# A change to a kernel

A Trainium2 kernel in raw Bass. Each change is traced through the code before it is run; then its result is given, and at the end why.

## The inputs

From the reference program:

~~~python
D_MODEL = 1024
BATCH = 1
SEQ = 256
DEPTH = 2
EPS = 1e-6
D_FF = 2816
CONV_WIDTH = 4
D_RG = D_MODEL // 2
RG_BLOCKS = 8
RG_C = 8.0
ML_HEADS = 4
D_ML = D_MODEL // 2
ML_HEAD_DIM = D_ML // ML_HEADS
ML_CHUNK = 128
D_AB_IN = 2 * D_RG + 4 * D_ML + 2 * ML_HEADS
NSA_HEADS = 16
NSA_GROUPS = 4
NSA_HEAD_DIM = 64
NSA_KV = NSA_GROUPS * NSA_HEAD_DIM
NSA_WIDTH = NSA_HEADS * NSA_HEAD_DIM
CMP_BLOCK = 32
CMP_STRIDE = 16
CMP_HIDDEN = 256
SEL_BLOCK = 64
SEL_TOPN = 8
WINDOW = 256
NSA_QBLOCK = 64
NSA_BRANCHES = 3
D_NSA_IN = NSA_WIDTH + 6 * NSA_KV + NSA_BRANCHES * NSA_HEADS
FORCED_SCORE = 1e6
N_EVEN = (DEPTH + 1) // 2
N_ODD = DEPTH // 2
DEPTH_2 = 1
CTX_LEN = 256
GRID_W = 64
POOL_WINDOWS = (2, 4, 8, 16)
POOL_WIDTH = D_MODEL // 2
POOL_GROUP = POOL_WIDTH // len(POOL_WINDOWS)
RET_HEADS = 4
RET_DK = 128
RET_DV = 256
RET_CHUNK = 128
ROPE_BASE = 10000.0
QK_WIDTH = RET_HEADS * RET_DK
V_WIDTH = RET_HEADS * RET_DV
OFF_POOL = 0
OFF_Q = OFF_POOL + POOL_WIDTH
def setup_inputs(seed=0):
    out = dict(first_inputs(seed))
    for name, value in second_inputs(seed + 1).items():
        if name != "x":
            out[name + "_2"] = value
    return out
def setup_inputs(seed=0):
    import zlib
    import numpy as np
    out = dict(_drawn_inputs(seed))
    spreads = {}
    factors = {'rg_b_r': 27.541,
     'rg_b_i': 8.0,
     'ml_conv_b': 5.144,
     'ml_b_i': 64.0,
     'nsa_pe_k': 8.0,
     'nsa_k_b1': 39.263,
     'nsa_v_b1': 7.943,
     'nsa_b_gate': 4.309,
     'norm_mix_g_2': 7.103,
     'norm_ffn_g_2': 36.376,
     'pool_scale_2': 3.134,
     'ret_norm_g_2': 24.036,
     'final_g_2': 7.757}
    for name, (base, spread) in spreads.items():
        noise = np.random.default_rng([zlib.crc32(name.encode()), seed]).standard_normal(out[name].shape)
        drawn = base * np.exp(spread * noise) if base else spread * noise
        out[name] = __import__('jax').numpy.asarray(drawn.astype(out[name].dtype))
    for name, factor in factors.items():
        out[name] = (out[name] * factor).astype(out[name].dtype)
    return out
~~~

## The kernel

This version passes the check below. Parts that the changes do not touch are left out, as marked.

~~~python
import concourse.bass as bass
from concourse import mybir
import numpy as np
from contextlib import ExitStack
F32 = mybir.dt.float32
F32R = mybir.dt.float32r
F16 = mybir.dt.float16
U32 = mybir.dt.uint32
ALU = mybir.AluOpType
ACT = mybir.ActivationFunctionType
AX = mybir.AxisListType
P = 128
T = 256
# ... lines 14 to 23 left out
CONV = 4
# ... lines 25 to 27 left out
N_CMP = (T - CMP_BLOCK) // CMP_STRIDE + 1
# ... lines 29 to 53 left out
        self.sem, self.base = sem, 0
    def at(self, n):
        return self.sem, n + self.base
class Chain:
    def __init__(self, eng, signal):
        self.eng, self.counter = eng, signal
    def __call__(self, ins):
        self.counter.base += 1
        ins.then_inc(self.counter.sem, 1)
# ... lines 63 to 65 left out
        self.nc, self.tag, self.at, self.end = nc, tag, start, end
# ... lines 67 to 78 left out
class Modulation:
    def __init__(self, kernel):
        self.k = kernel
        self.at = kernel.ring_end + 80384
# ... lines 83 to 88 left out
        self.rows, self.spill = work("rows", 2 * D), work("spill", D)
        self.late = [Arena(kernel.nc, f"modlate{kb}", kernel.ring_end + 1024 * kb, kernel.ring_end + 1024 * (kb + 4))("w", D)
                     for kb in (52, 65, 69, 73)]
        self.late_rows = Arena(kernel.nc, "modlaterows", kernel.ring_end + 48 * 1024, kernel.ring_end + 52 * 1024)("rows", D)
# ... lines 93 to 100 left out
    def cond_rows(self, part):
        return self.late_rows if part == "2B" else self.rows
    def load_rows(self, sp, part):
        rows = self.cond_rows(part)
        if COLUMNS[part][0]:
            sp.wait_ge(*self.summed.at(self.sums(COLUMNS[part][0])))
        sp.dma_start(rows, self.k.dram["cond_rows"][:, 0:rows.shape[1]].partition_broadcast(P).rearrange("p a d -> p (a d)")
                     ).then_inc(self.rows_here.sem, 16)
    def make_rows(self, act, part):
        at = list(COLUMNS).index(part) + 1
# ... lines 111 to 118 left out
    def column(self, dve, n, part):
        rows = self.cond_rows(part)
# ... lines 121 to 123 left out
        for s in range(2 if n < BOTH else 1):
            self.k.nc.vector.tensor_tensor_reduce(self.spill if n < BOTH and s == 0 else self.place(n), self.place(n),
                                                  rows[:, s * D:(s + 1) * D], 1.0, 0.0, ALU.mult, ALU.add,
# ... lines 127 to 152 left out
class Context:
    def __init__(self, kernel):
# ... lines 155 to 158 left out
        self.rows = work("in", TT * D).rearrange("p (t d) -> p t d", t=TT)
# ... lines 160 to 162 left out
        work.at = kernel.ring_end + 80 * 1024
# ... lines 164 to 173 left out
    def sync(self, sp):
        sp.wait_ge(*self.k.added.at(KD))
        sp.dma_start(self.rows, self.k.dram["ctx"].rearrange("(t p) d -> p t d", p=P)).then_inc(self.here.sem, 16)
# ... lines 177 to 181 left out
    def scalar_rows(self, act):
        s_ = self.k.nc.scalar
        act.wait_ge(*self.here.at(16 * 7))
        for t in range(TT):
            s_.activation(self.scaled_rows[:, t, :], self.rows[:, t, :], ACT.Square, accum_out=self.ss[:, t:t + 1]
                          ).then_inc(self.squared.sem, 1)
        act.wait_ge(*self.squared.at(TT))
        s_.activation(self.ss, self.ss, ACT.Sqrt, scale=1.0 / D, bias=self.k.eps).then_inc(self.var.sem, 1)
        act.wait_ge(*self.var.at(2))
        s_.activation(self.scaled_rows[:, 1, :], self.rows[:, 1, :], ACT.Copy, scale=self.ss[:, 1:2]).then_inc(self.scaled.sem, 1)
    def vector_rows(self, dve):
# ... lines 193 to 206 left out
        v_.tensor_scalar(self.scaled_rows[:, 0, :], self.rows[:, 0, :], self.ss[:, 0:1], None, ALU.mult).then_inc(self.scaled.sem, 1)
    def tensor(self, pe):
        pe.wait_ge(*self.scaled.at(TT))
        for k in range(KD):
            for t in range(TT):
                last = self.k.nc.tensor.transpose(self.k.psum[k // 2][:, (k % 2) * T + t * P:(k % 2) * T + (t + 1) * P],
                                                  self.scaled_rows[:, t, k * P:(k + 1) * P], self.k.ident)
# ... lines 214 to 239 left out
class Kernel:
    def __init__(self, nc, dram, out):
# ... lines 242 to 253 left out
        self.ident = keep("ident", P)
# ... lines 255 to 267 left out
        self.first, self.tiles = 0, 0
# ... lines 269 to 308 left out
    def counters(self, *names):
        return [self.counter(n) for n in names]
# ... lines 311 to 313 left out
        at = (n - N_TILES + 4) % RAW * TILE
        return self.raw[:, at:at + TILE]
    def parts(self, n):
        at = (self.highs(n) - (N_TILES - len(WHOLE)) + 1) % SPLIT * TILE
# ... lines 318 to 345 left out
    def make_high(self, act, n, loop=0):
# ... lines 347 to 352 left out
        cut = slice(0, self.width(n))
        self.nc.scalar.activation(self.parts(n)[0][:, cut], self.raw_slot(n)[:, cut], ACT.Copy).then_inc(self.high_done.sem, 1)
    def make_lows(self, pool, used_end):
        end = min(used_end + SPLIT, self.first + self.tiles)
        def low(n, loop=0):
# ... lines 358 to 366 left out
            for at, done in ((0, self.low_begun), (middle, self.low_done)):
                cut = slice(at, at + middle)
# ... lines 369 to 405 left out
    def product(self, out, stationary, moving, start, stop):
        (sh, sl), (mh, ml) = stationary, moving
        mm = self.nc.tensor.matmul
        mm(out, sh, mh, start=start, stop=False)
        mm(out, sh, ml, start=False, stop=False)
        return mm(out, sl, mh, start=False, stop=stop)
# ... lines 412 to 464 left out
    def banked_squares_act(self, act, sq):
        act.wait_ge(*self.xlow.at(KD))
        for b in range(KD // 2):
            ins = self.nc.scalar.activation(sq[:, 2 * b:2 * b + 2, :], self.banked(b), ACT.Square)
        ins.then_inc(self.squared.sem, 1)
# ... lines 470 to 490 left out
    def columns_pe(self, pe, bank, turned):
        pe.wait_ge(*self.root.at(1))
        for t in range(TT):
            last = self.nc.tensor.transpose(self.psum[bank][:, t * P:(t + 1) * P], self.R[:, t * P:(t + 1) * P], self.ident)
# ... lines 495 to 516 left out
    def cols_product(self, pe, g0, tile, actT, kn, b0, ready=None, done=None, banks=None):
        done = done or self.product_done
        for i in range(kn // 2):
# ... lines 520 to 522 left out
            for j in range(KD):
                if banks and i == j % 2 == 0:
                    pe.wait_ge(*banks(j // 2))
                for kk in range(2):
                    at = kk * D + j * P
                    last = self.mm(self.psum[b0 + j // 2][:, (j % 2) * T:(j % 2 + 1) * T],
                                   self.cut(w, slice(None), slice(at, at + P)), self.cut(actT, slice(None), 2 * i + kk),
# ... lines 530 to 535 left out
    def start(self):
        nc, ps = self.nc, self.psum
# ... lines 538 to 544 left out
        def _(sp):
            sp.dma_start(x_in[:, :, 0:512], x[:, :, 0:512]).then_inc(left.sem, 16)
            sp.dma_start(x_in[:, :, 512:], x[:, :, 512:]).then_inc(right.sem, 16)
            sp.dma_start(self.ident, self.dram["ident"]).then_inc(here.sem, 16)
            sp.dma_start(self.gains, self.dram["gains"].rearrange("p (n k) -> p n k", k=KD)).then_inc(here.sem, 16)
            tile = self.dram["stream"][0:1].rearrange("a p n -> p (a n)")
            for k in range(4):
                at = slice(k * 512, (k + 1) * 512)
# ... lines 553 to 563 left out
        def _(pe):
# ... lines 565 to 569 left out
            for b in range(KD // 2):
                if b == 2:
                    pe.wait_ge(*right.at(16))
                for k in (2 * b, 2 * b + 1):
                    for t in range(TT):
                        last = nc.tensor.transpose(ps[4 + b][:, (k % 2) * T + t * P:(k % 2) * T + (t + 1) * P],
                                                   x_in[:, t, k * P:(k + 1) * P], self.ident)
# ... lines 577 to 580 left out
    def ffn(self, g0, gain, part, beside=None, skip=0, early=None):
        nc, ps = self.nc, self.psum
        v_, s_ = nc.vector, nc.scalar
# ... lines 584 to 599 left out
        columns = lambda i: COLUMNS[part][each * (i - i0):each * (i - i0 + 1)] if i >= i0 else ()
# ... lines 601 to 604 left out
        bank = lambda i, up: ps[2 * (i % 2) + up]
# ... lines 606 to 631 left out
        def _(pe):
            def gate_up(i, second, loop):
# ... lines 634 to 638 left out
                for k in range(4):
# ... lines 640 to 651 left out
                    for c in range(4):
                        at = slice(k * 512 + c * P, k * 512 + (c + 1) * P)
# ... lines 654 to 656 left out
            def down(i, loop, start, stop):
# ... lines 658 to 661 left out
                for j in range(KD):
                    for f in range(2):
                        at = slice(f * D + j * P, f * D + (j + 1) * P)
# ... lines 665 to 694 left out
        def _(act):
            if first:
                for b in range(2):
                    self.spread_act(act, gain, (2 * b, 2 * b + 1))
                    for k in (2 * b, 2 * b + 1):
                        act.wait_ge(*(self.first_in[k] if k < 3 else self.loaded[0]).at(16))
                        at = slice(k * 512, (k + 1) * 512)
# ... lines 702 to 704 left out
                for i in (1, 2):
                    act.wait_ge(*self.loaded[i].at(16))
                    for k in range(4):
                        at = slice(k * 512, (k + 1) * 512)
# ... lines 709 to 746 left out
        def _(dve):
            if first:
                high, low = self.parts(g0)
                for b in range(2):
                    self.sum_dve(dve, b)
                    self.low_dve(dve, b, gain)
                    for k in (2 * b, 2 * b + 1):
                        at = slice(k * 512, (k + 1) * 512)
# ... lines 755 to 763 left out
                for i in (1, 2):
                    high, low = self.parts(g0 + i)
                    for k in range(4):
                        at = slice(k * 512, (k + 1) * 512)
# ... lines 768 to 820 left out
    def mm(self, out, lhsT, rhs, start, stop):
        if isinstance(lhsT, (tuple, list)):
            ins = self.product(out, lhsT, rhs, start, stop)
        else:
            ins = self.nc.tensor.matmul(out, lhsT, rhs, start=start, stop=stop)
        if self.owed:
            self.owed -= 1
            ins.then_inc(self.released.sem, 1)
        return ins
# ... lines 830 to 834 left out
    def settle(self, ins):
        if self.owed:
            self.owed -= 1
            ins.then_inc(self.released.sem, 1)
    def stationary_cols(self, out, w, c, actT, fresh=None, rest=None):
        for k in range(KD):
# ... lines 841 to 844 left out
            last = self.mm(out, self.cut(w, slice(None), slice(k * 256 + c * P, k * 256 + (c + 1) * P)),
                           self.cut(actT, slice(None), k), k == 0, k == KD - 1)
        return last
    def moving_cols(self, pe, outs, g0, tile, actT, done, last_use=True, fresh=None, between=None):
        for k in range(KD):
# ... lines 850 to 853 left out
            w = self.cut(self.ring_tile(pe, g0, tile + k // 4, k % 4 < 2), slice(None), slice((k % 4) * 512, (k % 4 + 1) * 512))
            for t in range(TT):
                last = self.mm(outs[t], self.cut(actT, slice(None), k, slice(t * P, (t + 1) * P)), w, k == 0, k == KD - 1)
# ... lines 857 to 860 left out
    def rows_product(self, pe, g0, tile, actT, kn, banks, done):
        for k in range(kn):
            w = self.ring_tile(pe, g0, tile + k // 2)
            for t in range(TT):
                for half in range(2):
                    at = (k % 2) * D + half * 512
                    last = self.mm(self.psum[banks[2 * t + half]][:, :],
                                   self.cut(actT, slice(None), k, slice(t * P, (t + 1) * P)),
                                   self.cut(w, slice(None), slice(at, at + 512)), k == 0, k == kn - 1)
# ... lines 870 to 892 left out
        s_, y = self.nc.scalar, self.lam_work[0]
# ... lines 894 to 922 left out
    def ab(self):
        nc, ps, G = self.nc, self.psum, G_AB
        v_, s_ = nc.vector, nc.scalar
# ... lines 926 to 935 left out
        work.at = self.constants_end
# ... lines 937 to 952 left out
        def over(name, at, n, parts=P, dt=F32):
# ... lines 954 to 966 left out
        done, freed, tapped, conv, z, ifs, rows, silus, gelu = self.counters(
# ... lines 968 to 977 left out
        bank = lambda n: ps[BANK[n]]
# ... lines 979 to 1002 left out
        def _(pe):
# ... lines 1004 to 1011 left out
            def rows_half(n, half, between={}):
# ... lines 1013 to 1015 left out
                for k in range(4 * half, 4 * half + 4):
# ... lines 1017 to 1019 left out
                    for t in range(TT):
                        last = self.mm(bank(n + t)[:, :], self.cut(self.xT, slice(None), k, slice(t * P, (t + 1) * P)),
                                       self.cut(w, slice(None), slice((k % 4) * 512, (k % 4 + 1) * 512)), k == 0, k == KD - 1)
# ... lines 1023 to 1035 left out
            def out_tile(i):
                w = self.ring_tile(pe, G, AB_OUT[i])
                for j in range(KD):
                    for kk in range(2):
                        at = kk * D + j * P
                        k = 2 * i + kk
                        last = self.mm(ps[4 + j // 2][:, (j % 2) * T:(j % 2 + 1) * T], self.cut(w, slice(None), slice(at, at + P)),
# ... lines 1043 to 1052 left out
            for k in range(KD):
                last = self.mm(ps[5][0:36, 0:T], self.cut(wif_parts, slice(None), k), self.cut(self.xT, slice(None), k),
# ... lines 1055 to 1070 left out
            for p in range(4):
# ... lines 1072 to 1074 left out
                for i in range(2):
                    c = 2 * (p % 2) + i
                    last = self.mm(ps[GB[p]][:, i * T:(i + 1) * T], self.cut(w, slice(None), slice((4 * (p // 2) + c) * P,
                                   (4 * (p // 2) + c + 1) * P)), self.cut(xc_parts, slice(None), c), True, True)
# ... lines 1079 to 1084 left out
            for n, rw in enumerate((al, mn)):
                for t in range(TT):
                    last = nc.tensor.transpose(ps[5][:, 8 * n + 4 * t:8 * n + 4 * t + 4], rw[:, t * P:(t + 1) * P], self.ident[0:4, 0:4])
# ... lines 1088 to 1121 left out
            for c in range(4):
                for t in range(TT):
                    last = nc.tensor.transpose(ps[c // 2][:, (c % 2) * T + t * P:(c % 2) * T + (t + 1) * P],
                                               xs[:, t, c * P:(c + 1) * P], self.ident)
# ... lines 1126 to 1132 left out
        def _(act):
# ... lines 1134 to 1148 left out
            for n, row in enumerate((ir, fr)):
                act.wait_ge(*rows.at(n + 1))
# ... lines 1151 to 1167 left out
            for p in range(4):
                act.wait_ge(*gates.at(p + 1))
                for i in range(2):
                    c = 2 * (p % 2) + i
                    ins = s_.activation((r, ig)[p // 2][:, c, :], pair(p)[:, i, :], ACT.Sigmoid, bias=cols[:, p // 2, c:c + 1])
                ins.then_inc(sig.sem, 1)
# ... lines 1174 to 1238 left out
        def _(dve):
# ... lines 1240 to 1250 left out
            def convolve(n):
# ... lines 1252 to 1254 left out
                for j in range(1, CONV):
                    ins = v_.scalar_tensor_tensor(acc if j < CONV - 1 else dst, src[:, j:j + T], taps[:, n, j:j + 1], acc,
                                                  ALU.mult, ALU.add)
                    if j < CONV - 1:
                        link(ins)
                ins.then_inc(conv.sem, 1)
# ... lines 1261 to 1269 left out
            for n, row in enumerate((ir, fr)):
                at = 32 * n
                v_.tensor_tensor(row, ps[5][at:at + 4, 0:T], self.R[at:at + 4, :], ALU.mult).then_inc(rows.sem, 1)
# ... lines 1273 to 1304 left out
            for b in range(2):
                ins = v_.scalar_tensor_tensor(u[:, 2 * b:2 * b + 2, :], u[:, 2 * b:2 * b + 2, :], 1.0, tanh[b],
                                              ALU.add, ALU.mult)
            ins.then_inc(u2.sem, 1)
# ... lines 1309 to 1342 left out
            for t in (1, 0):
                for h in range(4):
                    ins = v_.scalar_tensor_tensor(xs[:, t, h * P:(h + 1) * P], bank(18 + t)[:, h * P:(h + 1) * P],
                                                  rt[:, 4 * t + h:4 * t + h + 1], Hn[:, t, h, 0:128], ALU.mult, ALU.mult)
                ins.then_inc(n3.sem, 1)
# ... lines 1348 to 1371 left out
    def nsa(self):
        nc, ps, G = self.nc, self.psum, G_NSA
        v_, s_ = nc.vector, nc.scalar
# ... lines 1375 to 1379 left out
        qT = work("qT", 8 * T).rearrange("p (c t) -> p c t", c=8)
        kT = [work(f"kT{i}", 2 * T).rearrange("p (c t) -> p c t", c=2) for i in range(2)]
        work.at = self.nsa_small_end
        cneg = work("cneg", 32).rearrange("p (t n) -> p t n", t=TT)
        grow = work("grow", T, parts=48)
        X = [work(f"cmpX{i}", 2 * T).rearrange("p (g u) -> p g u", g=4) for i in range(2)]
# ... lines 1386 to 1392 left out
        kbd = work("kbd", 64).rearrange("p (a b n) -> p a b n", a=2, b=2)
        Vbd = work("Vbd", 2 * 512).rearrange("p (a h d) -> p a h d", a=2, h=8)
        Sc = work("Sc", TT * 256).rearrange("p (t h n) -> p t h n", t=TT, h=16)
        cs = work("cs", 96)
        cPT = work("cPT", 512).rearrange("p (a t) -> p a t", a=2)
        SB = [work(f"SB{i}", 768).rearrange("p (b n) -> p b n", b=2) for i in range(4)]
        PT = [work(f"PT{i}", 768).rearrange("p (b n) -> p b n", b=2) for i in range(2)]
        nm = [work(f"nm{i}", 4) for i in range(4)]
        sums = [work(f"sums{i}", 4) for i in range(4)]
        coef = [work(f"coef{i}", 4) for i in range(4)]
        gw_parts = tuple(work(f"gw{n}", 384, dt=F32R).rearrange("p (k n) -> p k n", k=KD) for n in ("high", "low"))
        grows, gturn, done, fd, z, gsplit, gsum, gated, turned_r, made_r, vdone, vready = self.counters(
            "nsa_gate_rows", "nsa_gates_turned", "nsa_done", "nsa_freed", "nsa_zero", "nsa_gw", "nsa_gates", "nsa_gates_ready",
            "nsa_root_turned", "nsa_root_column", "nsa_v", "nsa_v_ready")
        hdone, hrows, hturn, hready, c2, kready, c4, vbd, cscore, cexp, cpt, cpte, mxs, csum, repl = self.counters(
            "cm_hidden", "cm_rows", "cm_rows_turned", "cm_gelu", "cm_k2", "cm_k", "cm_R", "cm_vbd",
            "cm_scores", "cm_exp", "cm_turned", "cm_PT", "cm_max", "cm_scaled", "cm_repl")
        (sscaled,) = self.counters("at_scaled_dve")
# ... lines 1411 to 1417 stand in the diff
        bank = lambda n: ps[BANK[n]]
        before = lambda n: max([m for m in range(n) if BANK[m] == BANK[n]], default=-1)
        steps = [(c, br) for c in range(8) for br in range(2)]
        NS = len(steps)
        @self.block.sync
        def _(sp):
            self.loads(sp, G + 18)
        @self.block.gpsimd
        def _(pool):
            g_ = nc.gpsimd
            pool.wait_ge(*self.added.at(KD))
            self.clear_retired()
# ... lines 1430 to 1433 left out
            g_.memset(kbd.rearrange("p a b n -> p (a b n)"), 0.0).then_inc(z.sem, 1)
            self.make_lows(pool, G + 2)
            pool.wait_ge(*small.at(16 * 9))
            for i in range(2):
                pool.wait_ge(*fd.at(2 * i + 2))
                for m in range(2):
                    at = pe_[:, 16 * i + 8 * m:16 * i + 8 * m + 8].unsqueeze(1).to_broadcast([P, 64, 8])
                    g_.tensor_tensor(XP[i][m][:, 0:64, :], X[i].rearrange("p g (n j) -> p (g n) j", j=8), at, ALU.add
                                     ).then_inc(positions.sem, 1)
            self.make_lows(pool, G + 12)
            for n in range(NS):
                pool.wait_ge(*scoef.at(n + 1))
                for b, t, cut in ((0, 0, slice(0, P)), (0, 1, slice(P, 384)), (1, 0, slice(0, P))):
# ... lines 1447 to 1451 left out
        def _(pe):
            def project(n):
                if before(n) >= 0:
                    pe.wait_ge(*fd.at(before(n) + 1))
                w = self.ring_tile(pe, G, TILE_OF[n // 2], n % 2 == 0)
                self.stationary_cols(bank(n)[:, 0:T], w, n % 2, self.xT, pe if n == 0 else None,
                                     lambda: self.ring_tile(pe, G, TILE_OF[n // 2])).then_inc(done.sem, 1)
                if n % 2:
                    self.give_back(TILE_OF[n // 2])
            def hidden():
                for jj in range(16):
                    for i in range(2):
# ... lines 1464 to 1466 left out
                        last = self.mm(ps[5][64 * i:64 * i + 64, 0:256], blk, w[:, at:at + 256], jj == 0, jj == 15)
# ... lines 1468 to 1471 left out
            for n in range(8):
                project(n)
# ... lines 1474 to 1479 left out
            project(8)
            project(9)
            pe.wait_ge(*made_r.at(1))
            pe.wait_ge(*gsplit.at(2))
            for k in range(KD):
                last = self.mm(ps[4][0:48, 0:T], self.cut(gw_parts, slice(None), k), self.cut(self.xT, slice(None), k),
# ... lines 1486 to 1489 left out
            pe.wait_ge(*positions.at(4))
            hidden()
            project(10)
            pe.wait_ge(*grows.at(1))
            for t in range(TT):
                last = nc.tensor.transpose(ps[4][:, T + t * 48:T + (t + 1) * 48], grow[:, t * P:(t + 1) * P], self.ident[0:48, 0:48])
            last.then_inc(gturn.sem, 1)
            pe.wait_ge(*fd.at(7))
            pe.wait_ge(*hrows.at(1))
            for hc in range(2):
                last = nc.tensor.transpose(ps[7][:, hc * P:(hc + 1) * P], hrow[:, hc * P:(hc + 1) * P], self.ident)
            last.then_inc(hturn.sem, 1)
            project(11)
            pe.wait_ge(*hready.at(1))
            pe.wait_ge(*fd.at(6))
            for hc in range(2):
                last = self.mm(ps[6][:, 256:320], w2[:, hc, 0:128], hid[0][:, hc, :, :].rearrange("p g n -> p (g n)"),
                               hc == 0, hc == 1)
            last.then_inc(c2.sem, 1)
# ... lines 1509 to 1521 stand in the diff
                for hc in range(2):
                    rep = hidR[:, a, hc, :, :].rearrange("p r n -> p (r n)")
                    last = self.mm(ps[6][:, a * 64:(a + 1) * 64], rep, w2[:, hc, 128:192], hc == 0, hc == 1)
            last.then_inc(c4.sem, 1)
            project(15)
            def scores(n):
                c, br = steps[n]
                if n:
                    pe.wait_ge(*masked.at(n))
                else:
                    pe.wait_ge(*fd.at(16))
                    pe.wait_ge(*csum.at(1))
                for t in range(TT):
                    for b in range(2):
                        rows = slice(64 * b, 64 * b + 64)
                        last = nc.tensor.matmul(ps[4 + b][:, 0:P] if t == 0 else ps[4 + b][:, P:384],
                                                qT[rows, c, t * P:(t + 1) * P], kT[br][rows, c // 4, 0:(t + 1) * P],
                                                start=True, stop=True)
                last.then_inc(sco.sem, 1)
            def compressed_turn():
                pe.wait_ge(*csum.at(1))
                pe.wait_ge(*hready.at(2))
                for a in range(2):
                    for t in range(TT):
                        last = nc.tensor.transpose(ps[7][:, (2 * a + t) * P:(2 * a + t + 1) * P],
                                                   Sc[:, t, 8 * a:8 * a + 8, :].rearrange("p h n -> p (h n)"), self.ident)
# ... lines 1548 to 1551 left out
            def turn(n):
                pe.wait_ge(*sscale.at(n + 1))
                pe.wait_ge(*sscaled.at(n + 1))
                if n:
                    pe.wait_ge(*spa.at(n))
                    pe.wait_ge(*spd.at(n))
                else:
                    pe.wait_ge(*cpte.at(1))
                    pe.wait_ge(*vbd.at(2))
                for b in range(2):
                    for j in range(3):
# ... lines 1563 to 1577 stand in the diff
                    for b in range(2):
                        col = br * 256 + (2 * (c // 4) + b) * 64
                        last = nc.tensor.matmul(o[64 * b:64 * b + 64, t * P:T], vv[:, t, col:col + 64],
                                                PT[n % 2][:, b, 0:T] if t == 0 else PT[n % 2][:, b, T:384],
                                                start=False, stop=True, skip_group_check=True)
                last.then_inc(spv.sem, 1)
            for n in range(3, NS + 4):
                if n < NS:
# ... lines 1586 to 1591 stand in the diff
        @self.block.scalar
        def _(act):
            self.spread_act(act, gain)
            act.wait_ge(*small.at(16 * 9))
            s_.activation(gw_parts[0], gw, ACT.Copy).then_inc(gsplit.sem, 1)
            self.make_high(act, G + 2)
            self.banked_squares_act(act, sq)
            self.make_high(act, G + 3)
            self.root_act(act, 4)
            for n in (4, 9, 10):
                self.make_high(act, G + n)
# ... lines 1603 to 1609 left out
            for i in range(2):
                for hc in range(2):
                    at = P * hc + 64 * i
                    ins = s_.activation(hid[i][:, hc, :, 0:N_CMP],
                                        ps[7][:, at:at + 64].rearrange("p (g n) -> p g n", g=4)[:, :, 0:N_CMP],
                                        ACT.Gelu_apprx_tanh, bias=b1[:, 2 * i + hc:2 * i + hc + 1])
                ins.then_inc(hready.sem, 1)
            self.make_high(act, G + 11)
            act.wait_ge(*c2.at(1))
            for b in range(2):
                half = slice(64 * b, 64 * b + 64)
                s_.activation(kbd[half, :, b, :], ps[6][half, 256:320].rearrange("p (a b n) -> p a b n", a=2, b=2)[:, :, b, :],
                              ACT.Copy).then_inc(kready.sem, 1)
            act.wait_ge(*hready.at(2))
# ... lines 1624 to 1629 stand in the diff
            act.wait_ge(*mxs.at(1))
            s_.activation(ps[5][:, :], ps[5][:, :], ACT.Exp, scale=SC).then_inc(cexp.sem, 1)
            self.make_high(act, G + 13)
            self.make_high(act, G + 14)
            def exps(n):
                act.wait_ge(*masked.at(n + 1))
                if n >= 4:
                    act.wait_ge(*scoef.at(n - 3))
                for b in range(2):
                    for t, cut in enumerate((slice(0, P), slice(P, 384))):
                        w = SB[n % 4][:, b, cut]
# ... lines 1641 to 1646 left out
            s_.activation(cPT.rearrange("p a t -> p (a t)"), ps[7][:, :], ACT.Copy).then_inc(cpte.sem, 1)
            exps(2)
            act.wait_ge(*made_r.at(1))
            for t in range(TT):
                act.wait_ge(*vdone.at(t + 1))
                s_.activation(vv[:, t, :], ps[1 + t][:, :], ACT.Copy, scale=self.rcol[:, t:t + 1]).then_inc(vready.sem, 1)
# ... lines 1653 to 1672 left out
        def _(dve):
# ... lines 1674 to 1681 left out
            def unit(n):
                dve.wait_ge(*done.at(n + 1))
                b = bank(n)
                if n < 4:
                    for h in range(2):
                        rows = slice(64 * h, 64 * h + 64)
                        for odd in range(2):
                            ins = v_.tensor_tensor(X[n // 2][64 * odd:64 * odd + 64, 2 * (n % 2) + h, :], b[rows, odd:T:2],
                                                   self.R[rows, odd:T:2], ALU.mult)
                else:
                    o = qT[:, n - 4, :] if n < 12 else kT[(n - 12) // 2][:, n % 2, :]
                    ins = v_.tensor_tensor(o, b[:, 0:T], self.R, ALU.mult)
                ins.then_inc(fd.sem, 1)
# ... lines 1695 to 1703 left out
            for t in range(TT):
                ins = v_.scalar_tensor_tensor(gates[:, t, :, :].rearrange("p h b -> p (h b)"), ps[4][:, T + t * 48:T + (t + 1) * 48],
                                              self.rcol[:, t:t + 1], gb, ALU.mult, ALU.add)
            ins.then_inc(gated.sem, 1)
# ... lines 1708 to 1734 left out
            v_.tensor_tensor(Sc.rearrange("p t h n -> p (t h) n"), flat, co.unsqueeze(2).to_broadcast([P, 32, 16]), ALU.mult
# ... lines 1736 to 1739 left out
            for a in range(2):
                v_.tensor_tensor(Vbd[:, a, :, :], ps[6][:, a * 64:(a + 1) * 64].unsqueeze(1).to_broadcast([P, 8, 64]),
                                 blocks.unsqueeze(2).to_broadcast([P, 8, 64]), ALU.mult).then_inc(vbd.sem, 1)
            def coefs(n):
                c, br = steps[n]
# ... lines 1745 to 1749 left out
                v_.tensor_tensor(o, o, gates[:, :, 2 * c:2 * c + 2, 1 + br], ALU.mult).then_inc(scoef.sem, 1)
# ... lines 1751 to 1758 left out
            for n in range(NS + 3):
                if n < NS:
# ... lines 1761 to 1764 left out
                    for b in range(2):
                        for t, cut in enumerate((slice(0, P), slice(P, 384))):
# ... lines 1767 to 1800 left out
    def settle_pace(self, out):
        square = self.ident.bitcast(F16)[:, 0:P]
        for _ in range(2):
            self.nc.tensor.matmul(out, square, square, start=True, stop=True)
    def gate_row(self, part, banks):
        for k in range(KD):
            last = self.nc.tensor.matmul(self.psum[banks[k // 4]][:, (k % 4) * P:(k % 4 + 1) * P],
                                         self.modT[:, 8 * part + k, 0:1].to_broadcast([P, P]), self.ident,
                                         start=True, stop=True)
        return last
    def second(self):
        nc, ps, G = self.nc, self.psum, G_SECOND
        v_, s_ = nc.vector, nc.scalar
        self.begin_stage()
        KS = RET_DK ** -0.5
        c = self.context
        def at(name, kb, cols, dt=F32):
            return Arena(nc, f"mix2_{name}", self.ring_end + 1024 * kb - 64 * (kb >= 16), self.keep)(name, cols, dt=dt)
# ... lines 1819 to 1822 left out
        rows_ = at("rows", 12, 512).rearrange("p (s t) -> p s t", s=2)
# ... lines 1824 to 1842 left out
        S = at("S", 72, 2048).rearrange("p (s h e) -> p s h e", s=2, h=4)
# ... lines 1844 to 1852 left out
        both, shaped, lgy, lge, lgr = self.counters("s2_root_both", "s2_shaped", "s2_lgy", "s2_lge", "s2_lg")
# ... lines 1854 to 1874 left out
        def _(pe):
# ... lines 1876 to 1894 left out
            def scores(h):
# ... lines 1896 to 1899 left out
                for m in range(TT):
                    last = self.mm(ps[4 + h % 2][:, m * T:(m + 1) * T], qkT[:, 4 + h, m * P:(m + 1) * P], qkT[:, h, :], True, True)
                last.then_inc(sc_.sem, 1)
            def retained(h):
# ... lines 1904 to 1909 left out
                for t in range(TT):
                    o = ps[6 + h % 2][:, t * T:(t + 1) * T]
                    for m in range(TT):
                        self.mm(o, PTb[:, h % 2, m, t * P:(t + 1) * P], vn[:, m, h * 256:(h + 1) * 256], m == 0, False)
                    for s in range(2):
                        last = self.mm(o, qd[:, s, h, t * P:(t + 1) * P], S[:, s, h, :], False, s == 1)
# ... lines 1916 to 1922 left out
            for s in range(2):
                for h in range(4):
                    pe.wait_ge(*kw.at(8 * s + 2 * h + 2))
                    for t in range(TT):
                        last = self.mm(ps[4 + 2 * s + h // 2][:, (h % 2) * T:(h % 2 + 1) * T], kcw[:, s, h, t, :],
# ... lines 1928 to 1933 left out
            for n in range(2):
                for h in range(4):
                    for t in range(TT):
                        last = nc.tensor.transpose(ps[4 + 2 * n + h // 2][:, (h % 2) * T + t * P:(h % 2) * T + (t + 1) * P],
                                                   qkn[:, t, n * 512 + h * P:n * 512 + (h + 1) * P], self.ident)
# ... lines 1939 to 1958 left out
            for g in range(4):
                for s in range(TT):
                    last = self.mm(ps[4 + g // 2][:, (g % 2) * T:(g % 2 + 1) * T], pn[:, s, g * P:(g + 1) * P],
# ... lines 1962 to 1969 left out
            for g in range(4):
                last = self.mm(ps[6 + g // 2][:, (g % 2) * T:(g % 2 + 1) * T], w[:, g * P:(g + 1) * P], dT[:, g, :], True, True)
# ... lines 1972 to 1976 left out
            for k in range(KD):
                if k in (4, 6):
                    pe.wait_ge(*plow.at(k - 2))
                for t in range(TT):
                    last = nc.tensor.transpose(ps[4 + k // 2][:, (k % 2) * T + t * P:(k % 2) * T + (t + 1) * P],
                                               yflat[:, t, k * P:(k + 1) * P], self.ident)
# ... lines 1983 to 1996 left out
        def _(act):
# ... lines 1998 to 2000 left out
            def evict(n):
                v, b, who = units[n]
                for t in range(TT):
                    act.wait_ge(*done.at(2 * n + t + 1))
                    src, half = ps[(2 * n + t) % 4][:, :], slice(((b + 1) % 2) * 512, ((b + 1) % 2) * 512 + 512)
                    if b == 0:
                        ins = s_.activation(pn[:, t, :], src, ACT.Copy)
                    elif b == 1:
                        ins = s_.activation(qkn[:, t, 0:512], src, ACT.Copy)
                    elif b == 2:
                        ins = s_.activation(kc[:, t, :] if who == "c" else qkn[:, t, 512:], src, ACT.Copy, scale=KS)
                    else:
                        ins = s_.activation((vc if who == "c" else vn)[:, t, half], src, ACT.Copy)
                    ins.then_inc(freed.sem, 1)
# ... lines 2015 to 2023 left out
            for k in range(KD):
                ins = s_.activation(sq2[:, k, :], self.x[:, k, :], ACT.Square, scale=self.gains[:, 8, k:k + 1])
            ins.then_inc(self.squared.sem, 1)
# ... lines 2027 to 2133 left out
        def _(dve):
# ... lines 2135 to 2173 left out
            for t in range(TT):
# ... lines 2175 to 2181 left out
                ins = v_.tensor_tensor(hi, rc_, rd_, ALU.add)
                if t == 0:
                    link(ins)
            ins.then_inc(roped.sem, 2)
# ... lines 2186 to 2268 left out
    def peer(self):
        nc, ps, G, mod = self.nc, self.psum, G_PEER, self.modulation
        v_, s_, g_ = nc.vector, nc.scalar, nc.gpsimd
# ... lines 2272 to 2291 left out
        A = Arena(nc, "peerA", a_at, self.keep)("A", N * T).rearrange("p (n t) -> p n t", t=T)
        last_tile = Arena(nc, "peerL", a_at, self.keep)("last", 2 * D, dt=F32R).rearrange("p (s n) -> p s n", s=2)
        halves_of = lambda m, part: last_tile[:, part, :] if m == 2 * N - 1 else (high, low)[part][:, m % 2, :]
        at = lambda name, kb, cols: Arena(nc, f"peerT_{name}", self.ring_end + 1024 * kb - 64 * (kb >= 16), self.keep)(name, cols)
        keys = at("keys", 0, TILE)
        mod.rows = [at(f"row{i}", 8 + 2 * i, 512) for i in range(2)]
# ... lines 2298 to 2300 left out
        qT = at("qT", 16, 16 * T).rearrange("p (c t) -> p c t", c=16)
# ... lines 2302 to 2333 left out
        PIECES = [(0, slice(0, 512)), (0, slice(512, 1024)), (1, slice(0, 512)), (1, slice(512, 768)), (1, slice(768, 1024))]
# ... lines 2335 to 2345 left out
        def _(sp):
# ... lines 2347 to 2352 left out
            for m in range(2 * N):
                if m >= 3:
                    sp.wait_ge(*made_low.at(2 * (m - 3) + 2))
                half = slice(0, D) if m < N else slice(D, 2 * D)
# ... lines 2357 to 2370 left out
        def _(pool):
            self.make_lows(pool, N_TILES)
            for m, h in ((m, h) for m in range(2 * N) for h in range(2)):
                if m < 2 * N - 1:
                    cut = slice(h * 512, (h + 1) * 512)
# ... lines 2376 to 2383 left out
        def _(pe):
            def scores(b):
# ... lines 2386 to 2388 left out
                for t in range(TT):
                    for j in range(4):
                        c = 4 * b + j
                        last = self.mm(ps[4 + 2 * (b % 2) + t][:, j * P:(j + 1) * P], qT[:, c, t * P:(t + 1) * P],
# ... lines 2393 to 2434 left out
            for k in range(KD):
                pe.wait_ge(*xlow.at(k + 1))
                for n in range(2):
                    last = self.mm(ps[n][:, 0:T], self.cut(w, slice(None), slice(k * 256 + n * P, k * 256 + (n + 1) * P)),
                                   self.cut(self.xT, slice(None), k), k == 0, k == KD - 1)
# ... lines 2440 to 2442 left out
            for i in range(2):
                mod.turn(pe, i, ps[6 + i], mod.rows[i])
# ... lines 2445 to 2457 left out
            for n in range(N):
# ... lines 2459 to 2461 left out
                if n == TURN_AT:
                    pe.wait_ge(*tk3.at(1))
                    for t in range(TT):
                        for b, src in enumerate((weight, i1, i2)):
                            rows = src.rearrange("p (t r) k -> p t (r k)", t=TT)[:, t]
                            last = nc.tensor.transpose(ps[2 + b // 2][:, (b % 2) * T + t * P:(b % 2) * T + (t + 1) * P],
                                                       rows, self.ident)
# ... lines 2469 to 2481 left out
                if n == X_AT:
                    for t in range(TT):
                        for k in range(KD):
                            last = nc.tensor.transpose(ps[4 + 2 * t + k // 4][:, (k % 4) * P:(k % 4 + 1) * P],
                                                       self.x[:, k, t * P:(t + 1) * P], self.ident)
# ... lines 2487 to 2504 left out
        def _(act):
# ... lines 2506 to 2511 left out
            def split(m, h):
# ... lines 2513 to 2519 left out
                cut = slice(h * 512, (h + 1) * 512)
                s_.activation(halves_of(m, 0)[:, cut], xraw[:, m % 3, cut], ACT.Copy).then_inc(made_high.sem, 1)
            def gelu(n):
                act.wait_ge(*used.at(2 * n + 2))
                w = weighted(n)
                if w:
                    ins = s_.activation(ps[n % 2][:, 0:w], ps[n % 2][:, 0:w], ACT.Gelu)
                if w < T:
                    ins = s_.activation(A[:, n, w:], ps[n % 2][:, w:T], ACT.Gelu)
                ins.then_inc(gelued.sem, 1)
# ... lines 2530 to 2554 left out
            mod.row(act, ps[6], mod.rows[0])
# ... lines 2556 to 2559 left out
            mod.row(act, ps[7], mod.rows[1])
            self.make_high(act, G_QUERY + 2)
            for n in range(16):
                act.wait_ge(*done.at(n + 1))
                s_.activation(qT[:, n, :], ps[n % 4][:, 0:T], ACT.Copy).then_inc(freed.sem, 1)
# ... lines 2565 to 2637 left out
        def _(dve):
            link = Chain(dve, self.dve_chain)
            def top16(rows, src, spare, values, index):
                n0 = rows[0]
                for r in rows:
                    last = v_.max(values[:, r, 0:8], src[:, r - n0, :])
                link(last)
                for r in rows:
                    last = v_.max_index(index[:, r, 0:8], values[:, r, 0:8], src[:, r - n0, :])
                for r in rows:
                    last = v_.match_replace(spare[:, r - n0, :], values[:, r, 0:8], src[:, r - n0, :], -3.0e38)
                link(last)
                for r in rows:
                    last = v_.max(values[:, r, 8:16], spare[:, r - n0, :])
                link(last)
                for r in rows:
                    last = v_.max_index(index[:, r, 8:16], values[:, r, 8:16], spare[:, r - n0, :])
                link(last)
            def unit_rows(q):
                o = slice(4 * (q % 4), 4 * (q % 4) + 4)
# ... lines 2658 to 2699 left out
            for b in range(4):
                r = slice(4 * b, 4 * b + 4)
# ... lines 2702 to 2770 left out
            for h in range(2):
                m, cut = 2 * N - 1, slice(h * 512, (h + 1) * 512)
# ... lines 2773 to 2783 left out
            def mean(t):
                i = 2 * t
                dve.wait_ge(*tailed.at(i + 2))
                add = v_.scalar_tensor_tensor(squares[:, i:i + 1], squares[:, i:i + 1], EPS, squares[:, i + 1:i + 2], ALU.add, ALU.add)
                if t:
                    link(add)
                    dve.wait_ge(*tailed.at(5))
                    add = v_.tensor_tensor(squares[:, i:i + 1], squares[:, i:i + 1], squares[:, 4:5], ALU.add)
# ... lines 2792 to 2809 left out
    k.tiles = tiles
# ... lines 2811 to 2837 left out
    tiles = []
    downs = rows_tiles(w_down)
    for i in range(FFN_GROUPS):
        both = np.concatenate([w_gu[:, 256 * i:256 * (i + 1)], w_gu[:, D_FF + 256 * i:D_FF + 256 * (i + 1)]], 1)
# ... lines 2842 to 2852 left out
def nsa_q_order():
    order = []
    for c in range(8):
        for g in (2 * (c // 4), 2 * (c // 4) + 1):
            head = 4 * g + c % 4
            order += list(range(head * NSA_DH, (head + 1) * NSA_DH))
    return order
def layout(x, ffn1_norm, ffn1_w_gu, ffn1_w_down, mix_norm, ffn2_norm, ffn2_w_gu, ffn2_w_down, ab_w_in,
# ... lines 2861 to 2866 left out
    tiles = ffn_tiles(ffn1_w_gu[0], ffn1_w_down[0])
# ... lines 2868 to 2939 left out
    rows = T // 64
    row, col = np.repeat(np.arange(rows, dtype=np.float32), 64), np.tile(np.arange(64, dtype=np.float32), rows)
# ... lines 2942 to 2957 left out
    return dict(
        x=x[0], stream=stream, experts=experts, ident=np.eye(P, dtype=np.float32), gains=gains,
# ... lines 2960 to 2983 left out
~~~

## The check

Each version is built for the chip and then run in the instruction-level simulator with its race detector on. The run must end, and the outputs must be finite and agree with the reference within bounds. A version can fail by a data race, a semaphore race, a deadlock, NaN or inf, wrong values, a read of memory that it has not written, or a refusal by the build. The simulator fills memory that was never written with NaN and refuses most reads of bytes that still belong to an earlier tile.

## Change 1, to the kernel above

~~~diff
--- before.py
+++ after.py
@@ -1411,7 +1411,8 @@
         sco, masked, sexp, scoef, sscale, stn, spa, spd, spv, ohigh, olow = self.counters(
             "at_scores", "at_masked", "at_exp", "at_coef", "at_scaled", "at_turned", "at_PT_act", "at_PT_dve", "at_values",
             "at_o_high", "at_o_low")
-        positions, = self.counters("nsa_positions")
+        positions, ckeys, crows = self.counters("nsa_positions", "cm_key_rows", "cm_score_rows")
+        Srows = Sc.rearrange("p t h n -> p (t h n)")
         gain = self.gains[:, 4, :]
         TILE_OF = [0, 1, 2, 3, 4, 9, 10, 11]
         BANK = [0, 1, 2, 3, 5, 6, 7] + [n % 4 for n in range(11)]
@@ -1509,13 +1510,18 @@
             project(12)
             pe.wait_ge(*kready.at(2))
             pe.wait_ge(*fd.at(12))
+            for a in range(2):
+                for j in range(4):
+                    last = self.mm(ps[5][32 * j:32 * j + 32, a * T:(a + 1) * T],
+                                   kbd[:, a, :, :].rearrange("p b n -> p (b n)"), qT[:, 4 * a + j, :], True, True)
+            last.then_inc(ckeys.sem, 1)
+            project(13)
+            pe.wait_ge(*crows.at(1))
             for t in range(TT):
-                for c in range(8):
-                    at = t * 256 + c * 32
-                    last = self.mm(ps[5][:, at:at + 32], qT[:, c, t * P:(t + 1) * P],
-                                   kbd[:, c // 4, :, :].rearrange("p b n -> p (b n)"), True, True)
+                for a in range(2):
+                    last = nc.tensor.transpose(ps[5][:, (2 * t + a) * P:(2 * t + a + 1) * P],
+                                               Srows[:, a * T + t * P:a * T + (t + 1) * P], self.ident)
             last.then_inc(cscore.sem, 1)
-            project(13)
             project(14)
             pe.wait_ge(*repl.at(2))
             for a in range(2):
@@ -1563,15 +1569,18 @@
                         last = nc.tensor.transpose(ps[6 + b][:, j * P:(j + 1) * P], SB[n % 4][:, b, j * P:(j + 1) * P], self.ident)
                         self.settle(last)
                 last.then_inc(stn.sem, 1)
+            def compressed_values():
+                pe.wait_ge(*vbd.at(2))
+                pe.wait_ge(*vready.at(2))
+                for a in range(2):
+                    for j in range(4):
+                        c, rows = 4 * a + j, slice(32 * j, 32 * j + 32)
+                        last = nc.tensor.matmul(ps[c // 2][:, (c % 2) * T:(c % 2 + 1) * T],
+                                                Vbd[rows, a, 2 * j:2 * j + 2, :].rearrange("p h d -> p (h d)"),
+                                                cPT[rows, a, :], start=c % 2 == 0, stop=True, skip_group_check=True)
             def values(n):
                 c, br = steps[n]
                 o = ps[c // 2][:, (c % 2) * T:(c % 2 + 1) * T]
-                if n == 0:
-                    pe.wait_ge(*vbd.at(2))
-                    pe.wait_ge(*vready.at(2))
-                if br == 0:
-                    nc.tensor.matmul(o, Vbd[:, c // 4, 2 * (c % 4):2 * (c % 4) + 2, :].rearrange("p h d -> p (h d)"),
-                                     cPT[:, c // 4, :], start=c % 2 == 0, stop=True, skip_group_check=True)
                 pe.wait_ge(*spa.at(n + 1))
                 pe.wait_ge(*spd.at(n + 1))
                 for t in range(TT):
@@ -1586,6 +1595,8 @@
                     scores(n)
                 if n < NS + 3:
                     turn(n - 3)
+                if n == 4:
+                    compressed_values()
                 if n >= 4:
                     values(n - 4)
             self.cols_product(pe, G, 14, self.xT, KD, 4, olow)
@@ -1624,6 +1635,8 @@
             for a in range(2):
                 both = hid[1][:, :, 2 * a:2 * a + 2, :].rearrange("p c b n -> p c (b n)")
                 s_.activation(hidR[:, a], both.unsqueeze(2).to_broadcast([P, 2, 4, 32]), ACT.Copy).then_inc(repl.sem, 1)
+            act.wait_ge(*ckeys.at(1))
+            s_.activation(Srows, ps[5][:, :], ACT.Copy).then_inc(crows.sem, 1)
             act.wait_ge(*gated.at(1))
             s_.activation(g2, g2, ACT.Sigmoid).then_inc(gated.sem, 1)
             self.make_high(act, G + 12)
~~~

### Trace

1. The hunks in order.
- Hunk 1: new counters `ckeys`, `crows`; `Srows` is a flat [128, 512] view of `Sc`.
- Hunk 2 (PE): the 16 score matmuls become 8 matmuls with `kbd` stationary into `ps[5]` partitions `32 * j`, then `ckeys`; `project(13)` moves up; a wait on `crows`; four transposes from `Srows` into `ps[5]`; then `cscore`.
- Hunk 3 (PE): the compressed-value matmul leaves `values` for `compressed_values`, 8 matmuls with `rows = slice(32 * j, 32 * j + 32)` into `ps[0..3]`; the `vbd` and `vready` waits move with it.
- Hunk 4 (PE): the call at `n == 4`, before `values(0)`.
- Hunk 5 (ACT): wait on `ckeys`, copy `ps[5]` to `Srows`, increment `crows`.

2. Shapes of the new score matmuls. `kbd[:, a]` flattened is [128, 32], so K = 128, M = 32. `qT[:, 4 * a + j, :]` is [128, 256]. The output is partitions 32j to 32j+31, columns a·256 to a·256+255. Trips: a=0, j=0 gives partitions 0-31, columns 0-255; a=0, j=3 gives 96-127; a=1, j=3 gives 96-127, columns 256-511. All 512 columns of all 128 partitions are written. These are column tiles with one row group. The Trainium skill, PSUM — Partial Sum Buffer, allows different column tiles in one bank at once on disjoint partitions. Each has start set; the a=1 matmul clears the bits of the a=0 result in its quadrant but not the data, and nothing accumulates there afterwards.

3. Is `ps[5]` free and are the inputs ready? The waits `kready.at(2)` and `fd.at(12)` stand directly above, as for the old matmuls. `fd` 12 means units 0 to 11 are done, so `qT[:, 0..7]` is written (units 4 to 11) and unit 4, on `BANK[4] = 5`, is drained. The `hidden()` result in `ps[5]` was read before `hrows`, which PE waited for earlier; the line that makes `hrows` is left out.

4. Layout after the transposes. `Srows[32j + r, a·256 + tok]` is the score of chunk c = 4a+j, key index r. The transpose for (t, a) reads columns a·256 + t·128 onward and writes `ps[5]` columns (2t+a)·128 + 32j + r with the token on the partition. That equals t·256 + (4a+j)·32 + r, the old `at = t * 256 + c * 32` plus r. Check at t=1, a=1, j=2: 384 + 64 = 448; old 256 + 6·32 = 448. The values agree.

5. Ordering around `Srows`. ACT waits `ckeys.at(1)`, attached to the last matmul; matmuls complete in program order per the same page. The copy increments `crows`; PE waits `crows.at(1)` before overwriting `ps[5]`, which closes both the bank hazard and the read of `Srows`. The copy writes all 512 columns under the name `Sc` before the transposes read them. The DVE's later write `v_.tensor_tensor(Sc...)` reads the exponentiated scores, which come after `mxs`, `cexp` and so after `cscore`, attached to the last transpose; its own wait lines are left out. Whether `Sc`'s bytes overlap an earlier buffer depends on arena lines that are left out.

6. Deadlock question. ACT's new wait sits after the `repl` copies and before `gated.at(1)` and `make_high(act, G + 12)`. PE between `ckeys` and the `crows` wait runs `project(13)`, which uses `TILE_OF[6] = 10`; ACT makes the high part of `G + 10` early, in `for n in (4, 9, 10)`. `BANK[13]` is index 6 of the tail, bank 2; `before(13)` = 9, so it waits `fd.at(10)`, already met. Everything ACT does before the `ckeys` wait needs `c2` and `hready`, which PE supplies before `project(12)`. `repl.at(2)` is incremented before ACT blocks. No cycle forms in the printed lines.

7. Values of `compressed_values`. The old matmul contracted over 128 partitions of `Vbd[:, a, 2j:2j+2, :]`, masked by `blocks`. `cPT` partition is (h, n) with h of 8 and n of 16, so heads 2j and 2j+1 lie on partitions 32j to 32j+31. The slice keeps exactly those rows. Both operands start at partition 32j, so the row position matches; K = 32, M = 128, N = 256.

8. Written-bits. c=0 starts bank 0 and writes columns 0-255; c=1 has start false and finds clear bits on columns 256-511, so overwrites. Likewise c=2,3 in bank 1, c=4,5 in bank 2, c=6,7 in bank 3. The later `values` matmuls have `start=False` and add where bits are set. No start follows in banks 0 to 3, so the sums hold.

9. Are banks 0 to 3 free this early? Banks 1 and 2 are read by ACT into `vv`; `vready.at(2)` covers both. Bank 3 last held unit 14 and bank 0 unit 15 (`BANK[15]`, index 8, bank 0); `scores(0)` waited `fd.at(16)`. `cPT` is covered by `cpte.at(1)` in `turn(0)` at n=3, one trip before. The moved waits still precede `values(0)`.

10. Neighbours on PE inside `compressed_values`. The sequence with row tile and bank:
- c=0: rows 0-31, bank 0, columns 0-255
- c=1: rows 32-63, bank 0, columns 256-511
- c=2: rows 64-95, bank 1
- c=3: rows 96-127, bank 1
- c=4 to 7 repeat this in banks 2 and 3.
Each output covers all 128 partitions, so c=0 and c=1 write the same bank and the same four quadrants from different row tiles. Does anything separate them? The loop body holds only the matmul: no `then_inc`, no `wait_ge`. The Trainium skill, TensorE: Matmul & The Clock Gate, states that matmuls in distinct row groups run concurrently, starting about 4 ns apart; program order of start and end leaves them overlapping for nearly all of their 256 columns. The PSUM page states that different row tiles cannot access one bank at the same time, that software must synchronise them, and that such writes raise the collision error even though the columns are disjoint from the reader's view of addresses, since the unit is bank and quadrant. The old matmul used all 128 rows, so it was no row tile. The two row tiles in `scores` go to `ps[4 + b]`, separate banks. `skip_group_check=True` concerns the accumulation group and adds no ordering. The conflict occurs four times, first at c=0 with c=1.

11. Remaining places. `values(0)` follows c=7 with waits on `spa` and `spd` and uses full-row matmuls. The removed block took only the `vbd` and `vready` waits, both kept. No new space is taken. The row tile at partition 96 and the column tile at 96 are both among the positions the skill lists.

12. Weighing. Layout, counts and semaphores of the score path close at `ckeys`, `crows` and `cscore`. The one open fault is step 10: back-to-back writes from row tiles 0 and 32 into `ps[0]` with no semaphore between them, on every schedule. The forecast is a PSUM bank conflict at the second matmul of `compressed_values`; a refusal at build time of the same pattern or of a partition-96 tile is the lesser alternative.

Verdict before the run: it fails with a data race (chance of passing: 22 in 100).

### Result

The version failed with a data race.

~~~text
PsumBankConflict: PSUM bank conflict (core 0): PE WRITE(bank0) and the earlier PE WRITE(bank0) both use PSUM bank 0, partitions 0-31, and nothing orders them: the earlier instruction is PE instruction #6104 and engine PE is only synchronized with PE instructions through #6093. PSUM collision: two Tensor Engine matmuls from different row tiles (stationary operands at SBUF partitions 0 and 32, tiling mode 32x128) write the same PSUM bank quadrant (partitions 0-127 and 0-127) without ordering. The PE array runs different row tiles of one tiling mode concurrently; on trn2 this is NRT error 1004 (PSUM_COLLISION) at 4 or more fp32 columns per matmul and silently wrong sums at 1-2 columns.
Prior Instruction I-6278 :  PE Matmult wait:S[nsa_v_ready]>=2 out=[dt.float32@bank0_set:[[512, 128], [1, 256]]] in=[dt.float32@nsa_cPT_5404_set:[[512, 32], [1, 256]], dt.float32@nsa_Vbd_5401_set:[[1024, 32], [1, 128]]] start_tensor_calc=True stop_tensor_calc=True tile_size=(32, 128) tile_position=(0, 0) 
Current Instruction I-6279 :  PE Matmult out=[dt.float32@bank0_set+256:[[512, 128], [1, 256]]] in=[dt.float32@nsa_cPT_5404_set+16384:[[512, 32], [1, 256]], dt.float32@nsa_Vbd_5401_set+32896:[[1024, 32], [1, 128]]] start_tensor_calc=False stop_tensor_calc=True tile_size=(32, 128) tile_position=(32, 0) 
~~~

## Trying a fix

Step 10 found this fault: #6104 (I-6278) is c=0 at tile_position (0, 0), I-6279 is c=1 at (32, 0), both on bank0. Each even chunk must complete before its odd partner writes. Two passes need one PE wait; the row tiles in `scores` already use separate banks.

~~~diff
--- before.py
+++ after.py
@@ -1573,10 +1573,15 @@
                 pe.wait_ge(*vbd.at(2))
                 pe.wait_ge(*vready.at(2))
-                for a in range(2):
-                    for j in range(4):
-                        c, rows = 4 * a + j, slice(32 * j, 32 * j + 32)
+                for odd in range(2):
+                    if odd:
+                        pe.wait_ge(*ckeys.at(2))
+                    for c in range(odd, 8, 2):
+                        a, j = c // 4, c % 4
+                        rows = slice(32 * j, 32 * j + 32)
                         last = nc.tensor.matmul(ps[c // 2][:, (c % 2) * T:(c % 2 + 1) * T],
                                                 Vbd[rows, a, 2 * j:2 * j + 2, :].rearrange("p h d -> p (h d)"),
                                                 cPT[rows, a, :], start=c % 2 == 0, stop=True, skip_group_check=True)
+                    if not odd:
+                        last.then_inc(ckeys.sem, 1)
             def values(n):
                 c, br = steps[n]
~~~

Within a pass, the four chunks write banks 0 to 3 once each, and the wait orders the second pass after the first. Even chunks still clear the bits before odd chunks overwrite columns 256-511. The second `ckeys` increment follows PE's `crows` wait, hence ACT's `ckeys.at(1)`, so that wait stays unambiguous and no semaphore is added. The remaining risk is `values(0)` writing bank 0 in a full-row mode straight afterwards, or an unseen later fault. Passing is likely. Chance of passing: 84 in 100.

The patched version passed the check.

The run confirms that one PE wait between the passes clears the conflict; the patched version was not run on a chip. It cures the fault, with a little more order than each pair needs: c=1 also waits for c=6. Within a pass only two row positions alternate. "Each even chunk must complete" holds for these start flags; with them swapped, odd chunks could go first. No other printed place needs mending.

## Why change 1 failed

The deciding rule is in the Trainium skill, PSUM — Partial Sum Buffer: different row tiles may not write one bank quadrant at once, disjoint columns or not, and software must order them. Before the change each matmul took all 128 rows of `Vbd` and `cPT`, so it was no row tile.

A chip would be harmed: the same page reports error 1004 at 4 or more fp32 columns, and these matmuls write 256.

The trace in hindsight. The forecast before the first run was right, and step 10 decided it.

Step 11 holds in "uses full-row matmuls": the contraction in `values` is over `vv[:, t, col:col + 64]` with all partitions. Step 6 is false in one detail: PE does not supply `hready`; ACT increments it on its `ACT.Gelu_apprx_tanh` activations. PE supplies `hturn` and `c2`, both before `project(12)`, so the conclusion that no cycle forms stands.

Steps 3 and 5 rested partly on left-out lines (those that make `hrows`, the DVE waits, the arena). The patched version keeps the score path and the partition-96 tiles, so the build accepts them and the simulator finds no fault there. The first run stopped before the pairs in banks 1 to 3; the patch orders those too.

To carry over. When a matmul's operands are sliced to fewer partitions so that it becomes a row tile, list row position and PSUM bank for consecutive matmuls. Different row tiles of one tiling mode writing one bank quadrant need a semaphore wait that covers the earlier matmul's completion, or an explicit drain between them, even on disjoint columns; row tiles that write separate banks, as in `scores`, need none.
